# Shared-expert gate/up work moved from the routing phase into the tail of the output-projection block

A Trainium2 kernel in raw Bass, reviewed for correctness before it was run.

## The reference

~~~python
import math
import jax, jax.numpy as jnp
from jax import lax
import numpy as np
D_MODEL = 1024
BATCH = 1
SEQ = 512
DEPTH = 1
CHUNK = 64
PLE_DIM = 256
SG_BLOCK = 128
SG_GROUPS = 4
SG_WIDTH = 512
SG_GROUP_CH = SG_WIDTH // SG_GROUPS
SB_HEADS = 8
SB_HEAD_DIM = 64
SB_WIDTH = SB_HEADS * SB_HEAD_DIM
SB_QBLOCK = 128
IN_SIZES = (SG_WIDTH, SG_WIDTH, SB_WIDTH, SB_WIDTH, SB_WIDTH, D_MODEL, D_MODEL)
IN_PROJ_WIDTH = 2 * SG_WIDTH + 3 * SB_WIDTH + 2 * D_MODEL
IN_SPLITS = (SG_WIDTH, 2 * SG_WIDTH, 2 * SG_WIDTH + SB_WIDTH, 2 * SG_WIDTH + 2 * SB_WIDTH,
             2 * SG_WIDTH + 3 * SB_WIDTH, 2 * SG_WIDTH + 3 * SB_WIDTH + D_MODEL)
N_EXPERTS = 64
N_GROUPS = 8
TOPK_GROUPS = 4
TOP_K = 8
EXPERT_FF = 256
SHARED_FF = 256
ROUTED_SCALE = 2.5
MOE_BLOCK = 128
LN_EPS = 1e-5
DEEPNORM_ALPHA = (2.0 * DEPTH) ** 0.25
DEEPNORM_BETA = (8.0 * DEPTH) ** -0.25
kernel_name = "hybrid_sgmlp_stickbreak_moe_deepnorm"
def layer_norm(x, g, b):
    xf = x.astype(jnp.float32)
    mu = jnp.mean(xf, axis=-1, keepdims=True)
    xc = xf - mu
    var = jnp.mean(jnp.square(xc), axis=-1, keepdims=True)
    y = xc * lax.rsqrt(var + LN_EPS)
    return (y * g.astype(jnp.float32) + b.astype(jnp.float32)).astype(x.dtype)
def spatial_gating(u, v, ln_g, ln_b, w_s, b_s):
    bsz, seq, _ = u.shape
    nb = seq // SG_BLOCK
    v = layer_norm(v, ln_g, ln_b).reshape(bsz, nb, SG_BLOCK, SG_GROUPS, SG_GROUP_CH)
    pos = jnp.arange(SG_BLOCK)
    mask = (pos[None, :] // CHUNK) <= (pos[:, None] // CHUNK)
    w = jnp.where(mask[None], w_s, jnp.zeros_like(w_s))
    s = jnp.einsum('gij,bnjgc->bnigc', w, v) + b_s.T[None, None, :, :, None]
    return u * s.reshape(bsz, seq, SG_WIDTH)
def stick_breaking_attention(q, k, v):
    bsz, seq, _, _ = q.shape
    q = q.transpose(0, 2, 1, 3)
    k = k.transpose(0, 2, 1, 3)
    v = v.transpose(0, 2, 1, 3)
    scale = 1.0 / math.sqrt(SB_HEAD_DIM)
    outs = []
    for blk in range(seq // SB_QBLOCK):
        lo = blk * SB_QBLOCK
        hi = lo + SB_QBLOCK
        z = jnp.einsum('bhqd,bhkd->bhqk', q[:, :, lo:hi], k[:, :, :hi]).astype(jnp.float32) * scale
        t_idx = lo + jnp.arange(SB_QBLOCK)[:, None]
        s_idx = jnp.arange(hi)[None, :]
        causal = s_idx < t_idx
        log_1m = jnp.where(causal, jax.nn.log_sigmoid(-z), 0.0)
        tail = lax.cumsum(log_1m, axis=3, reverse=True) - log_1m
        a = jnp.where(causal, jnp.exp(jax.nn.log_sigmoid(z) + tail), 0.0)
        outs.append(jnp.einsum('bhqk,bhkd->bhqd', a.astype(v.dtype), v[:, :, :hi]))
    o = jnp.concatenate(outs, axis=2)
    return o.transpose(0, 2, 1, 3).reshape(bsz, seq, SB_WIDTH)
def moe_ffn(x, router_w, router_bias, w_gate, w_up, w_down, sh_gate, sh_up, sh_down):
    bsz, seq, dm = x.shape
    n_tok = bsz * seq
    xf = x.reshape(n_tok, dm)
    scores = jax.nn.sigmoid((xf @ router_w).astype(jnp.float32))
    sel = scores + router_bias.astype(jnp.float32)
    grp = jnp.sum(lax.top_k(sel.reshape(n_tok, N_GROUPS, N_EXPERTS // N_GROUPS), 2)[0], axis=-1)
    _, gidx = lax.top_k(grp, TOPK_GROUPS)
    gmask = jnp.any(gidx[:, :, None] == jnp.arange(N_GROUPS)[None, None, :], axis=1)
    emask = jnp.repeat(gmask, N_EXPERTS // N_GROUPS, axis=1)
    _, eidx = lax.top_k(jnp.where(emask, sel, -jnp.inf), TOP_K)
    wsel = jnp.take_along_axis(scores, eidx, axis=1)
    wsel = wsel / jnp.sum(wsel, axis=-1, keepdims=True) * ROUTED_SCALE
    n_assign = n_tok * TOP_K
    flat_e = eidx.reshape(n_assign).astype(jnp.int32)
    flat_tok = jnp.repeat(jnp.arange(n_tok, dtype=jnp.int32), TOP_K)
    flat_w = wsel.reshape(n_assign)
    order = jnp.argsort(flat_e)
    sorted_e = flat_e[order]
    counts = jnp.bincount(flat_e, length=N_EXPERTS).astype(jnp.int32)
    starts = jnp.cumsum(counts) - counts
    padded = (counts + MOE_BLOCK - 1) // MOE_BLOCK * MOE_BLOCK
    pad_ends = jnp.cumsum(padded)
    pad_starts = pad_ends - padded
    dest = pad_starts[sorted_e] + jnp.arange(n_assign, dtype=jnp.int32) - starts[sorted_e]
    n_blocks = n_assign // MOE_BLOCK + N_EXPERTS
    n_rows = n_blocks * MOE_BLOCK
    row_tok = jnp.full((n_rows,), n_tok, jnp.int32).at[dest].set(flat_tok[order])
    row_w = jnp.zeros((n_rows,), jnp.float32).at[dest].set(flat_w[order])
    block_e = jnp.minimum(jnp.searchsorted(pad_ends, jnp.arange(n_blocks, dtype=jnp.int32) * MOE_BLOCK,
                                           side='right'), N_EXPERTS - 1)
    x_pad = jnp.concatenate([xf, jnp.zeros((1, dm), xf.dtype)], axis=0)
    def expert_block(args):
        tok, e = args
        xb = x_pad[tok]
        hb = jax.nn.silu(xb @ w_gate[e]) * (xb @ w_up[e])
        return hb @ w_down[e]
    yb = lax.map(expert_block, (row_tok.reshape(n_blocks, MOE_BLOCK), block_e))
    yb = yb.reshape(n_rows, dm) * row_w[:, None].astype(yb.dtype)
    routed = jax.ops.segment_sum(yb, row_tok, num_segments=n_tok + 1)[:n_tok]
    shared = (jax.nn.silu(xf @ sh_gate) * (xf @ sh_up)) @ sh_down
    return (routed + shared).reshape(bsz, seq, dm)
def setup_inputs(seed: int = 0) -> dict:
    key = jax.random.key(seed)
    ks = jax.random.split(key, 26)
    L = DEPTH
    D = D_MODEL
    def nrm(k, shape, scale):
        return jax.random.normal(k, shape, jnp.float32) * scale
    return {
        "x": nrm(ks[0], (BATCH, SEQ, D), 1.0),
        "p": nrm(ks[1], (DEPTH, BATCH, SEQ, PLE_DIM), 1.0),
        "ln_in_g": 1.0 + nrm(ks[2], (D,), 0.02),
        "ln_in_b": nrm(ks[3], (D,), 0.02),
        "w_in": nrm(ks[4], (L, D, IN_PROJ_WIDTH), D ** -0.5),
        "sg_ln_g": 1.0 + nrm(ks[5], (L, SG_WIDTH), 0.02),
        "sg_ln_b": nrm(ks[6], (L, SG_WIDTH), 0.02),
        "sg_w_s": nrm(ks[7], (L, SG_GROUPS, SG_BLOCK, SG_BLOCK), SG_BLOCK ** -0.5),
        "sg_b_s": 1.0 + nrm(ks[8], (L, SG_GROUPS, SG_BLOCK), 0.1),
        "w_branch_a": nrm(ks[9], (L, SG_WIDTH, D), SG_WIDTH ** -0.5),
        "w_branch_b": nrm(ks[10], (L, SB_WIDTH, D), SB_WIDTH ** -0.5),
        "w_out": nrm(ks[11], (L, D, D), D ** -0.5 * DEEPNORM_BETA),
        "ln1_g": 1.0 + nrm(ks[12], (L, D), 0.02),
        "ln1_b": nrm(ks[13], (L, D), 0.02),
        "router_w": nrm(ks[14], (L, D, N_EXPERTS), D ** -0.5),
        "router_bias": nrm(ks[15], (L, N_EXPERTS), 0.01),
        "moe_w_gate": nrm(ks[16], (L, N_EXPERTS, D, EXPERT_FF), D ** -0.5),
        "moe_w_up": nrm(ks[17], (L, N_EXPERTS, D, EXPERT_FF), D ** -0.5),
        "moe_w_down": nrm(ks[18], (L, N_EXPERTS, EXPERT_FF, D), EXPERT_FF ** -0.5 * DEEPNORM_BETA),
        "sh_w_gate": nrm(ks[19], (L, D, SHARED_FF), D ** -0.5),
        "sh_w_up": nrm(ks[20], (L, D, SHARED_FF), D ** -0.5),
        "sh_w_down": nrm(ks[21], (L, SHARED_FF, D), SHARED_FF ** -0.5 * DEEPNORM_BETA),
        "ple_w_proj": nrm(ks[22], (L, PLE_DIM, D), PLE_DIM ** -0.5 * DEEPNORM_BETA),
        "ple_w_gate": nrm(ks[23], (L, D, D), D ** -0.5),
        "ln2_g": 1.0 + nrm(ks[24], (L, D), 0.02),
        "ln2_b": nrm(ks[25], (L, D), 0.02),
    }
def reference(x, p, ln_in_g, ln_in_b, w_in, sg_ln_g, sg_ln_b, sg_w_s, sg_b_s, w_branch_a, w_branch_b,
              w_out, ln1_g, ln1_b, router_w, router_bias, moe_w_gate, moe_w_up, moe_w_down,
              sh_w_gate, sh_w_up, sh_w_down, ple_w_proj, ple_w_gate, ln2_g, ln2_b):
    bsz, seq, _ = x.shape
    h = layer_norm(x, ln_in_g, ln_in_b)
    for i in range(DEPTH):
        proj = h @ w_in[i]
        u, v_sg, q, k, v_sb, g_a, g_b = jnp.split(proj, IN_SPLITS, axis=-1)
        y_a = spatial_gating(jax.nn.gelu(u), jax.nn.gelu(v_sg), sg_ln_g[i], sg_ln_b[i], sg_w_s[i], sg_b_s[i])
        y_b = stick_breaking_attention(q.reshape(bsz, seq, SB_HEADS, SB_HEAD_DIM),
                                       k.reshape(bsz, seq, SB_HEADS, SB_HEAD_DIM),
                                       v_sb.reshape(bsz, seq, SB_HEADS, SB_HEAD_DIM))
        merged = jax.nn.sigmoid(g_a) * (y_a @ w_branch_a[i]) + jax.nn.sigmoid(g_b) * (y_b @ w_branch_b[i])
        h = layer_norm(DEEPNORM_ALPHA * h + merged @ w_out[i], ln1_g[i], ln1_b[i])
        r = DEEPNORM_ALPHA * h + moe_ffn(h, router_w[i], router_bias[i], moe_w_gate[i], moe_w_up[i],
                                         moe_w_down[i], sh_w_gate[i], sh_w_up[i], sh_w_down[i])
        r = r + jax.nn.sigmoid(r @ ple_w_gate[i]) * (p[i] @ ple_w_proj[i])
        h = layer_norm(r, ln2_g[i], ln2_b[i])
    return h
_drawn_inputs = setup_inputs
def setup_inputs(seed=0):
    import zlib
    import numpy as np
    out = dict(_drawn_inputs(seed))
    spreads = {}
    factors = {'sg_ln_g': 3.49, 'sg_ln_b': 3.434, 'ln2_g': 2.854, 'ln2_b': 2.807}
    for name, (base, spread) in spreads.items():
        noise = np.random.default_rng([zlib.crc32(name.encode()), seed]).standard_normal(out[name].shape)
        drawn = base * np.exp(spread * noise) if base else spread * noise
        out[name] = __import__('jax').numpy.asarray(drawn.astype(out[name].dtype))
    for name, factor in factors.items():
        out[name] = (out[name] * factor).astype(out[name].dtype)
    return out
~~~

## The kernel before

This version passed the check below.

Parts that the change does not touch are left out, as marked.

~~~python
from contextlib import ExitStack
import concourse.bass as bass
from concourse import mybir
P = 128
D = 1024
SEQ = 512
NT = SEQ // P
KD = D // P
SG = 512
SGG = 4
HEADS = 8
HD = 64
NE = 64
NGRP = 8
FF = 256
PLE = 256
LN_EPS = 1e-5
ALPHA = 2.0 ** 0.25
ROUTED_SCALE = 2.5
SLOTS = 96
FAR = 4096.0
HC = 2048
NSPLIT = 4
NRAW = 2
DENSE_PIECES = 26
# ... lines 26 to 30 left out
ALU = mybir.AluOpType
ACT = mybir.ActivationFunctionType
AX = mybir.AxisListType.X
KB = 1024
# ... lines 35 to 123 left out
def set_constants(nc, m, pool, base_set, constants_set):
    nc.gpsimd.memset(m.ident[:], 0.0).then_inc(base_set, 1)
    nc.gpsimd.memset(m.ident_bf[:], 0.0).then_inc(base_set, 1)
    nc.gpsimd.memset(m.future_bf[:], 0.0).then_inc(base_set, 1)
    nc.gpsimd.memset(m.earlier_bf[:], 1.0).then_inc(base_set, 1)
    nc.gpsimd.memset(m.ones_bf[:], 1.0).then_inc(base_set, 1)
    nc.gpsimd.memset(m.lower_grp[:], 1.0).then_inc(base_set, 1)
    nc.gpsimd.memset(m.eps[:], LN_EPS).then_inc(base_set, 1)
    pool.wait_ge(base_set, 7)
    for eye in (m.ident, m.ident_bf):
# ... lines 134 to 149 left out
class NormSemaphores:
    def __init__(self, nc, ctx):
        def sem(name):
            return ctx.enter_context(nc.semaphore(f"norm_{name}"))
# ... lines 154 to 160 left out
class RowNorm:
# ... lines 162 to 169 left out
    def store(self, sp, t, rows):
        sp.wait_ge(self.s.normed, self.before + t + 1)
        sp.dma_start(rows[t * P:(t + 1) * P, :], self.m.x[:, t]).then_inc(self.s.rows_out, 16)
    def stored(self, sp):
        sp.wait_ge(self.s.rows_out, 16 * (self.before + NT))
    def chained(self, dve, ins):
        self.s.links += 1
# ... lines 177 to 183 left out
    def deviate(self, act, t):
        act.wait_ge(self.s.moments, self.before + t + 1)
        deviation(self.nc, self.m, t).then_inc(self.s.rooted, 1)
    def finish(self, dve, t):
        dve.wait_ge(self.s.rooted, self.before + t + 1)
        scale_and_shift(self.nc, self.m, lambda ins: self.chained(dve, ins), t).then_inc(self.s.stats_done, 1)
    def centre(self, act, t):
        m = self.m
        act.wait_ge(self.s.stats_done, self.before + t + 1)
        self.nc.scalar.activation(m.x[:, t], m.x[:, t], ACT.Identity, bias=m.nmr[:, t],
                                  scale=m.rstd[:, t]).then_inc(self.s.scaled, 1)
    def gain(self, dve, t):
        m = self.m
        if t == 0:
            dve.wait_ge(self.s.affine_in, self.affine_count)
        dve.wait_ge(self.s.scaled, self.before + t + 1)
        self.nc.vector.tensor_tensor(m.x[:, t], m.x[:, t], m.ln_g[:], ALU.mult).then_inc(self.s.gained, 1)
    def shift(self, eng, t, unit=None):
        m = self.m
        if t == 0:
            eng.wait_ge(self.s.affine_in, self.affine_count)
        eng.wait_ge(self.s.gained, self.before + t + 1)
        (unit or self.nc.gpsimd).tensor_tensor(m.x[:, t], m.x[:, t], m.ln_b[:], ALU.add).then_inc(self.s.normed, 1)
    def view(self, t):
        b = self.banks[t % len(self.banks)]
        return self.ps[:, b:b + 2].rearrange("p b (k n) -> p (b k) n", n=P)
    def turn(self, pe, t):
        b = self.banks[t % len(self.banks)]
        pe.wait_ge(self.s.normed, self.before + t + 1)
        if t >= len(self.banks):
            pe.wait_ge(self.s.lo_done, self.before + t + 1 - len(self.banks))
        for k in range(KD):
            last = self.nc.tensor.transpose(self.ps[:, b + k // 4, (k % 4) * P:(k % 4 + 1) * P],
                                            self.m.x[:, t, k::KD], self.m.ident[:])
        last.then_inc(self.s.turned, 1)
    def high_part(self, act, t):
        act.wait_ge(self.s.turned, self.before + t + 1)
        self.nc.scalar.activation(self.m.act_hi[:, :, t * P:(t + 1) * P], self.view(t),
                                  ACT.Copy).then_inc(self.s.hi_done, 1)
    def low_part(self, dve, t):
        m = self.m
        dve.wait_ge(self.s.hi_done, self.before + t + 1)
        self.nc.vector.tensor_tensor(m.act_lo[:, :, t * P:(t + 1) * P], self.view(t),
                                     m.act_hi[:, :, t * P:(t + 1) * P].bitcast(F32),
                                     ALU.subtract).then_inc(self.s.lo_done, 1)
def dense_pieces(a):
    def columns(w, k, c, half):
# ... lines 231 to 246 left out
class WeightRing:
    def __init__(self, nc, m, ctx, tag, pieces, raw):
        self.nc, self.m, self.pieces, self.raw = nc, m, pieces, raw
        self.slots = len(raw)
        self.loaded = [ctx.enter_context(nc.semaphore(f"{tag}_loaded{i}")) for i in range(self.slots)]
        self.hi_split = ctx.enter_context(nc.semaphore(f"{tag}_hi_split"))
        self.lo_split = ctx.enter_context(nc.semaphore(f"{tag}_lo_split"))
        self.freed = {}
    def load(self, sp, i):
        if i >= self.slots:
            sp.wait_ge(self.lo_split, i - self.slots + 1)
        dst = self.raw[i % self.slots].rearrange("p (k n) -> p k n", n=512)
        src = self.pieces[i]
# ... lines 260 to 264 left out
    def loads_of(self, i):
        return 16 * sum(1 + isinstance(self.pieces[j], tuple) for j in range(i % self.slots, i + 1, self.slots))
    def split_hi(self, act, i):
        act.wait_ge(self.loaded[i % self.slots], self.loads_of(i))
        if i >= NSPLIT:
            act.wait_ge(*self.freed[i - NSPLIT])
        self.nc.scalar.activation(self.m.w_hi[:, i % NSPLIT], self.raw[i % self.slots],
                                  ACT.Copy).then_inc(self.hi_split, 1)
    def split_lo(self, eng, i, unit=None):
        eng.wait_ge(self.hi_split, i + 1)
        (unit or self.nc.vector).tensor_tensor(self.m.w_lo[:, i % NSPLIT], self.raw[i % self.slots],
                                     self.m.w_hi[:, i % NSPLIT].bitcast(F32),
                                     ALU.subtract).then_inc(self.lo_split, 1)
    def ready(self, pe, i):
        pe.wait_ge(self.lo_split, i + 1)
    def hi(self, i):
        return self.m.w_hi[:, i % NSPLIT].rearrange("p (k n) -> p k n", n=512)
# ... lines 282 to 298 left out
class FirstExperts:
    def __init__(self, nc, m, ctx, a, acc_odd_dram):
        def sem(name):
            return ctx.enter_context(nc.semaphore(f"moe_{name}"))
# ... lines 303 to 316 left out
    def clear(self, pool, q):
        self.nc.gpsimd.memset(self.m.xg[q][:], 0.0).then_inc(self.cleared, 1)
    def store_zeros(self, pool):
        pool.wait_ge(self.cleared, 1)
        for t in range(NT):
            self.nc.gpsimd.dma_start(self.acc_odd[t * P:(t + 1) * P, :], self.m.xg[0][:]).then_inc(self.put[1], 16)
class MergedTurn:
    BANKS = (3, 5)
    def __init__(self, nc, m, ps, ctx):
        self.nc, self.m, self.ps = nc, m, ps
        self.turned, self.hi_done, self.lo_done, self.rows_in = (
            ctx.enter_context(nc.semaphore(f"merged_{n}")) for n in ("turned", "hi_done", "lo_done", "rows_in"))
# ... lines 329 to 331 left out
    def turn(self, pe, t):
        if t >= 2:
            pe.wait_ge(self.lo_done, t - 1)
        b = self.BANKS[t % 2]
        for k in range(KD):
# ... lines 337 to 342 left out
    def low_part(self, dve, t):
        dve.wait_ge(self.hi_done, t + 1)
        self.nc.vector.tensor_tensor(self.m.act_lo[:, :, t * P:(t + 1) * P], self.view(t),
                                     self.m.act_hi[:, :, t * P:(t + 1) * P].bitcast(F32),
                                     ALU.subtract).then_inc(self.lo_done, 1)
def mix_block(nc, m, ps, norm_semaphores, a, h0, ring, merged_turn):
    MAIN, SIDE, Z, TURN, YB = (0, 1), 2, (3, 4), (5, 6), 7
    NA = NT * HEADS
    with ExitStack() as ctx:
        def sem(name):
            return ctx.enter_context(nc.semaphore(f"mix_{name}"))
# ... lines 354 to 365 left out
        chain, base_set, constants_set = sem("chain"), sem("base_set"), sem("constants_set")
        s_norm = norm_semaphores
        norm = RowNorm(nc, m, ps, s_norm, banks=(3, 5))
        for c in range(5):
# ... lines 370 to 374 left out
        SPLIT_AFTER_STEP = {13: (14,), 15: (15,), 16: (16,), 29: (17,), 31: (18, 19)}
        SPLIT_AFTER_GATE = {10: (20,), 11: (21,), 12: (22,)}
# ... lines 377 to 406 left out
        def _(pe):
# ... lines 408 to 443 left out
            for t in range(NT):
                pe.wait_ge(s_norm.lo_done, t + 1)
                rows_unit(t, 0, t)
            pe.wait_ge(small_in, 64)
# ... lines 448 to 656 left out
        def _(dve):
# ... lines 658 to 729 left out
            for t in range(NT):
                copy_out(16 + t, m.vsb[:, t])
            ring.split_lo(dve, 12)
            ring.split_lo(dve, 13)
            for b in range(2):
                last = nc.vector.memset(m.stick[:, b, P:SEQ + 1:P], 1.0)
# ... lines 736 to 748 left out
            for s in range(NA + 3):
# ... lines 750 to 763 left out
                for i in SPLIT_AFTER_STEP.get(s, ()):
                    ring.split_lo(dve, i)
            for t in range(NT):
                dve.wait_ge(yb_hi, t + 1)
# ... lines 768 to 770 left out
            for g in range(8, 16):
                merge(g)
                for i in SPLIT_AFTER_GATE.get(g, ()):
                    ring.split_lo(dve, i)
                if g == 14:
                    ring.split_lo(dve, 23)
                    merged_turn.low_part(dve, 0)
            merged_turn.low_part(dve, 1)
def out_block(nc, m, ps, norm_semaphores, a, h0, h1, ring, merged_turn, routing, early):
    MAIN = (2, 7)
    FIRST = DENSE_PIECES - 4
    with ExitStack() as ctx:
        def sem(name):
            return ctx.enter_context(nc.semaphore(f"out_{name}"))
        summed, added = sem("summed"), sem("added")
        for half in range(2):
            ring.freed[FIRST + half], ring.freed[FIRST + 2 + half] = (summed, 2 * NT - 1), (summed, 2 * NT)
        norm = RowNorm(nc, m, ps, norm_semaphores, banks=(0,))
        block = ctx.enter_context(nc.Block())
        @block.sync
        def _(sp):
            norm.load_affine(sp, a["ln1_g"][0], a["ln1_b"][0])
            routing.load_router(sp)
            early.load_gate_up(sp, Expert(0, 0, 0))
            ring.load(sp, FIRST + 4)
            sp.wait_ge(merged_turn.lo_done, NT)
            early.load_gate_up(sp, Expert(0, 0, 1))
            ring.load(sp, FIRST + 5)
            for t in range(NT):
                norm.store(sp, t, h1)
            norm.stored(sp)
        @block.tensor
        def _(pe):
            for u in range(2 * NT):
                t, c = divmod(u, 2)
                if c == 0:
                    pe.wait_ge(merged_turn.lo_done, t + 1)
                if u >= 2:
                    pe.wait_ge(added, u - 1)
                for kk in range(KD):
                    i = FIRST + 2 * c + kk // 4
                    if t == 0 and kk % 4 == 0:
                        ring.ready(pe, i)
                    last = product3(nc, ps[:, MAIN[u % 2]], m.act_hi[:, kk, t * P:(t + 1) * P],
                                    m.act_lo[:, kk, t * P:(t + 1) * P], ring.hi(i)[:, kk % 4],
                                    ring.lo(i)[:, kk % 4], kk == 0, kk == KD - 1)
                last.then_inc(summed, 1)
                if c == 1:
                    if t + 2 < NT:
                        merged_turn.turn(pe, t + 2)
                    if t >= 1:
                        norm.turn(pe, t - 1)
            norm.turn(pe, NT - 1)
        @block.scalar
        def _(act):
            ring.split_hi(act, FIRST + 2)
            ring.split_hi(act, FIRST + 3)
            for t in range(NT):
                if t + 2 < NT:
                    merged_turn.high_part(act, t + 2)
                if t >= 1:
                    norm.high_part(act, t - 1)
                norm.deviate(act, t)
                norm.centre(act, t)
            routing.split_router_high(act)
            ring.split_hi(act, FIRST + 4)
            ring.split_hi(act, FIRST + 5)
            norm.high_part(act, NT - 1)
        @block.vector
        def _(dve):
            ring.split_lo(dve, FIRST + 2)
            ring.split_lo(dve, FIRST + 3)
            dve.wait_ge(merged_turn.rows_in, 16 * NT)
            for t in range(NT):
                for c in range(2):
                    u = 2 * t + c
                    dve.wait_ge(summed, u + 1)
                    row = m.x[:, t, c * 512:(c + 1) * 512]
                    last = nc.vector.scalar_tensor_tensor(out=row, in0=row, scalar=ALPHA, in1=ps[:, MAIN[u % 2]],
                                                          op0=ALU.mult, op1=ALU.add).then_inc(added, 1)
                dve.wait_ge(added, 2 * t + 2)
                norm.statistics(dve, t)
                if t + 2 < NT:
                    merged_turn.low_part(dve, t + 2)
                norm.finish(dve, t)
                if t >= 1:
                    norm.low_part(dve, t - 1)
                norm.gain(dve, t)
            dve.wait_ge(norm_semaphores.normed, norm.before + NT - 1)
            norm.shift(dve, NT - 1, nc.vector)
            routing.split_router_low(dve)
            ring.split_lo(dve, FIRST + 4)
            ring.split_lo(dve, FIRST + 5)
            norm.low_part(dve, NT - 1)
        @block.gpsimd
        def _(pool):
            for t in range(NT - 1):
                norm.shift(pool, t)
                if t == 1:
                    early.clear(pool, 0)
                    early.store_zeros(pool)
class Routing:
    LOGIT, SCORE, MAIN, POS, ALL = 0, 3, (1, 2), 6, 7
    TURN, SUM = (4, 3), (5, 1)
    GU_PIECE = DENSE_PIECES
    def __init__(self, nc, m, ps, ctx, a, ring, acc_dram, acc_odd_dram):
        def sem(name):
            return ctx.enter_context(nc.semaphore(f"route_{name}"))
        self.nc, self.m, self.ps, self.a, self.ring = nc, m, ps, a, ring
        self.acc, self.acc_odd = acc_dram, acc_odd_dram
        self.router_in, self.down_in = sem("router_in"), sem("down_in")
        self.router_hi, self.router_split, self.logits, self.logits_out, self.logits_turned, self.scored = (
            sem("router_hi"), sem("router_split"), sem("logits"), sem("logits_out"), sem("logits_turned"), sem("scored"))
        self.picked, self.counted, self.peak_ready = sem("picked"), sem("counted"), sem("peak_ready")
        self.gu_sum, self.silu_out, self.h_ready = sem("gu_sum"), sem("silu_out"), sem("h_ready")
        self.turned, self.hT_ready, self.summed, self.acc_ready = (sem("turned"), sem("hT_ready"), sem("summed"),
                                                                   sem("acc_ready"))
        self.chain, self.index_base = sem("chain"), sem("index_base")
        self.links = 0
    def load_router(self, sp):
        m, a = self.m, self.a
        sp.dma_start(m.router[:], a["router_w"][0].rearrange("(p k) n -> p k n", p=P)).then_inc(self.router_in, 16)
        sp.dma_start(m.r_bias[:], a["router_bias"][0].partition_broadcast(P)).then_inc(self.router_in, 16)
    def load_down(self, sp):
        sp.dma_start(self.m.sh_down[:], self.a["sh_w_down"][0].rearrange("(p j) n -> p (j n)", p=P)) \
          .then_inc(self.down_in, 16)
    def set_tags(self, pool):
        nc, m = self.nc, self.m
        for t in range(NT):
            nc.gpsimd.memset(m.tags[:, t, :, 0:1], float(t * P))
            nc.gpsimd.iota(m.tags[:, t, :, 1:2], pattern=[[0, NE], [0, 1]], base=0, channel_multiplier=1,
                           allow_small_or_imprecise_dtypes=True)
            last = nc.gpsimd.memset(m.tags[:, t, :, 2:3], -FAR)
        last.then_inc(self.index_base, 1)
    def store_rows(self, pool, put):
        for t in range(NT):
            pool.wait_ge(self.acc_ready, t + 1)
            self.nc.gpsimd.dma_start(self.acc[t * P:(t + 1) * P, :], self.m.x[:, t]).then_inc(put, 16)
    def score(self, pe):
        nc, m, ps = self.nc, self.m, self.ps
# ... lines 911 to 915 left out
    def turn_scores(self, pe):
# ... lines 917 to 921 left out
        last.then_inc(self.logits_turned, 1)
    def gate_up(self, pe, t):
        nc, m, ps, ring = self.nc, self.m, self.ps, self.ring
        if t >= 2:
# ... lines 926 to 951 left out
    def down(self, pe, t):
# ... lines 953 to 963 left out
        last.then_inc(self.summed, 1)
    def split_router_high(self, act):
        act.wait_ge(self.router_in, 32)
        self.nc.scalar.activation(self.m.r_hi[:], self.m.router[:], ACT.Copy).then_inc(self.router_hi, 1)
    def sigmoid(self, act):
        act.wait_ge(self.logits_turned, 1)
        self.nc.scalar.activation(self.m.score[:],
                                  self.ps[:, self.SCORE, 0:NT * NE].rearrange("p (t e) -> p t e", e=NE),
                                  ACT.Sigmoid).then_inc(self.scored, 1)
    def silu(self, act, t):
        act.wait_ge(self.gu_sum, t + 1)
        self.nc.scalar.activation(self.m.sh_h[:, t], self.ps[:, self.MAIN[t % 2], 0:FF],
# ... lines 976 to 981 left out
    def chained(self, dve, ins):
        self.links += 1
        ins.then_inc(self.chain, 1)
        dve.wait_ge(self.chain, self.links)
    def split_router_low(self, dve):
        m = self.m
        dve.wait_ge(self.router_hi, 1)
# ... lines 989 to 1049 left out
    def place(self, dve):
# ... lines 1051 to 1057 left out
        dve.wait_ge(self.peak_ready, 1)
    def times_up(self, dve, t):
        dve.wait_ge(self.silu_out, t + 1)
        self.nc.vector.tensor_tensor(self.m.sh_h[:, t], self.m.sh_h[:, t], self.ps[:, self.MAIN[t % 2], FF:2 * FF],
# ... lines 1062 to 1068 left out
def experts_block(nc, m, ps, a, h1, acc_dram, acc_odd_dram, CAP, early, routing, embedding):
    GU, HT, XT, Y, TAGS = (0, 1), 2, 3, 5, 7
    LEAD = 2
    LEAD4 = 4
    ROUNDS = -(-SEQ // CAP)
    QUADS = NE // 4
    STORES = NT - 1
    w_down = a["moe_w_down"][0]
    with ExitStack() as ctx:
        def sem(name):
            return ctx.enter_context(nc.semaphore(f"moe_{name}"))
# ... lines 1080 to 1141 left out
        def _(pe):
# ... lines 1143 to 1154 left out
            def turn_x(x):
# ... lines 1156 to 1160 left out
                last.then_inc(x_turned, 1)
            def gate_up(x, half):
                pe.wait_ge(gu_lo, 2 * x.it + half + 1 + 2 * LEAD)
                if half == 0:
# ... lines 1165 to 1188 left out
                        rows, cols = slice(j * CAP, (j + 1) * CAP), slice(j * D + c * 512, j * D + (c + 1) * 512)
                        last = product3(nc, ps[0:CAP, Y + c], m.hT_hi[:, x.b, rows], m.hT_lo[:, x.b, rows],
                                        m.dn_hi[:, x.b, cols], m.dn_lo[:, x.b, cols], j == 0, j == 1)
                last.then_inc(y_sum, 1)
            def body(r):
                with pe.If(r > 0):
                    for q in range(4):
                        locate(Expert(r, 0, q))
                    turn_x(Expert(r, 0, 0))
                def step(x, at=99):
                    if at == 1:
                        pe.wait_ge(routing.acc_ready, NT)
                    if at != 0:
                        turn_h(x.next(-1))
                    gate_up(x, 0)
                    if not -4 <= at <= -1:
                        locate(x.next(4))
                    gate_up(x, 1)
                    if at != -1:
                        turn_x(x.next(1))
                    if at != 0:
                        down(x.next(-1))
                all_experts(pe, r, step)
                turn_h(Expert(r, QUADS - 1, 3))
                down(Expert(r, QUADS - 1, 3))
            routing.score(pe)
            routing.turn_scores(pe)
            routing.gate_up(pe, 0)
            routing.gate_up(pe, 1)
            routing.count(pe)
            routing.gate_up(pe, 2)
            locate(Expert(0, 0, 0))
            locate(Expert(0, 0, 1))
            routing.gate_up(pe, 3)
            locate(Expert(0, 0, 2))
            locate(Expert(0, 0, 3))
            routing.turn_h(pe, 0)
            routing.turn_h(pe, 1)
            for t in range(NT):
                routing.down(pe, t)
                if t + 2 < NT:
                    routing.turn_h(pe, t + 2)
            turn_x(Expert(0, 0, 0))
            rounds(pe, body)
            embedding.tensor(pe)
        @block.scalar
        def _(act):
            def split(x, half):
                act.wait_ge(gu_in[x.b][half], 32 * x.turn2)
                act.wait_ge(gu_sum if half else half_used, x.it - 2 + 1 + LEAD)
                nc.scalar.activation(m.w_hi[:, 2 * x.b + half], m.gu_raw[:, 2 * x.b + half],
                                     ACT.Copy).then_inc(gu_hi, 1)
            def split_down(x):
                act.wait_ge(dn_in[x.b], 16 * x.turn2)
                act.wait_ge(y_sum, x.it - 2 + 1 + LEAD)
                nc.scalar.activation(m.dn_hi[:, x.b], m.dn_raw[:, x.b], ACT.Copy).then_inc(dn_hi, 1)
            def split_x(x):
                act.wait_ge(x_turned, x.it + 1 + LEAD4)
                nc.scalar.activation(m.xgT_hi[:, x.b].rearrange("p (c n) -> p c n", c=2), x_banks(),
                                     ACT.Copy).then_inc(x_hi, 1)
            def silu(x):
                act.wait_ge(gu_sum, x.it + 1 + LEAD)
                nc.scalar.activation(m.silu[0:CAP, x.b], ps[0:CAP, GU[x.b], 0:FF], ACT.Silu).then_inc(silu_out, 1)
            def split_hT(x):
                act.wait_ge(h_turned, x.it + 1)
# ... lines 1254 to 1256 left out
                act.wait_ge(put[x.b], 16 * (x.turn2 + STORES))
                nc.scalar.activation(m.y[x.b][0:CAP].rearrange("p (c n) -> p c n", n=512), ps[0:CAP, Y:Y + 2],
                                     ACT.Copy,
                                     scale=m.found[0:CAP, bass.ds(x.e, 1), 1:2].rearrange("p o c -> p (o c)")) \
                  .then_inc(y_ready, 1)
            def body(r):
                with act.If(r > 0):
                    for q in range(2):
                        split(Expert(r, 0, q), 0)
                        split(Expert(r, 0, q), 1)
                    split_x(Expert(r, 0, 0))
                def step(x, at=99):
                    if at != 0:
                        split_hT(x.next(-1))
                    if at not in (0, -1):
                        split(x.next(1), 0)
                        split(x.next(1), 1)
                    silu(x)
                    if at != -1:
                        split_x(x.next(1))
                    split_down(x)
                    if at != 0:
                        scale_y(x.next(-1))
                all_experts(act, r, step)
                split_hT(Expert(r, QUADS - 1, 3))
                scale_y(Expert(r, QUADS - 1, 3))
            act.sem_inc(y_ready, LEAD)
            split(Expert(0, 0, 0), 0)
            routing.sigmoid(act)
            split(Expert(0, 0, 0), 1)
            for t in range(NT):
                routing.silu(act, t)
            split(Expert(0, 0, 1), 0)
            routing.copy_hT(act, 0)
            routing.copy_hT(act, 1)
            split(Expert(0, 0, 1), 1)
            routing.copy_hT(act, 2)
            routing.copy_hT(act, 3)
            split_x(Expert(0, 0, 0))
            rounds(act, body)
            embedding.scalar(act)
        @block.vector
        def _(dve):
            def one_hot(x):
                dve.wait_ge(located, x.it - 1 + LEAD)
                nc.vector.tensor_tensor(m.onehot[:, x.b],
                                        m.slots[:, bass.ds(x.r * CAP, CAP)].unsqueeze(1).to_broadcast([P, NT, CAP]),
                                        m.slot_of[:, :, bass.ds(x.e, 1)].to_broadcast([P, NT, CAP]),
                                        ALU.is_equal).then_inc(hot_ready, 1)
            def find(x):
                dve.wait_ge(located, x.it + 1 + LEAD)
                nc.vector.tensor_reduce(m.found[0:CAP, bass.ds(x.e, 1), :].rearrange("p o c -> p (o c)"),
                                        ps[0:CAP, TAGS, 0:6].rearrange("p (c x) -> p c x", x=3),
                                        AX, ALU.add).then_inc(found, 1)
                dve.wait_ge(found, x.it + 1 + LEAD)
                dve.wait_ge(x_turned, x.it - 4 + 1 + LEAD4)
                nc.vector.tensor_scalar(m.get_idx[x.q][0:CAP],
                                        m.found[0:CAP, bass.ds(x.e, 1), 0:1].rearrange("p o c -> p (o c)"),
# ... lines 1315 to 1328 left out
            def split_x(x):
                dve.wait_ge(x_hi, x.it + 1)
                nc.vector.tensor_tensor(m.xgT_lo[:, x.b].rearrange("p (c n) -> p c n", c=2), x_banks(),
                                        m.xgT_hi[:, x.b].bitcast(F32).rearrange("p (c n) -> p c n", c=2),
                                        ALU.subtract).then_inc(x_lo, 1)
            def times_up(x):
                dve.wait_ge(silu_out, x.it + 1)
                nc.vector.tensor_tensor(m.h[0:CAP, x.b], m.silu[0:CAP, x.b], ps[0:CAP, GU[x.b], FF:2 * FF],
                                        ALU.mult).then_inc(h_ready, 1)
            def split_hT(x):
# ... lines 1339 to 1341 left out
            def body(r):
# ... lines 1343 to 1351 left out
                def step(x, at=99):
                    if at != 0:
                        split_hT(x.next(-1))
                    if at not in (0, -1):
                        split(x.next(1), 0)
                    if not -4 <= at <= -1:
                        find(x.next(4))
                    if at not in (0, -1):
                        split(x.next(1), 1)
                    times_up(x)
                    if at != -1:
                        split_x(x.next(1))
                    if at == 0:
                        dve.wait_ge(put[0], 16 * NT)
                    split_down(x)
                    if at != -1:
                        put_list(x)
                    if not -5 <= at <= -1:
                        one_hot(x.next(5))
                all_experts(dve, r, step)
                split_hT(Expert(r, QUADS - 1, 3))
                put_list(Expert(r, QUADS - 1, 3))
            dve.sem_inc(found, LEAD)
            dve.sem_inc(x_lo, LEAD)
            dve.sem_inc(h_ready, LEAD)
            dve.sem_inc(gu_lo, 2 * LEAD)
            dve.sem_inc(dn_lo, LEAD)
            dve.sem_inc(hT_lo, LEAD)
            dve.sem_inc(located, LEAD)
            routing.copy_logits(dve)
            routing.pick(dve)
            routing.times_up(dve, 0)
            routing.weigh(dve)
            routing.place(dve)
            routing.times_up(dve, 1)
            one_hot(Expert(0, 0, 0))
            one_hot(Expert(0, 0, 1))
            find(Expert(0, 0, 0))
            one_hot(Expert(0, 0, 2))
            find(Expert(0, 0, 1))
            one_hot(Expert(0, 0, 3))
            routing.times_up(dve, 2)
            routing.times_up(dve, 3)
            find(Expert(0, 0, 2))
            find(Expert(0, 0, 3))
            one_hot(Expert(0, 0, 4))
            dve.wait_ge(gu_lo, 2 + 2 * LEAD)
            split(Expert(0, 0, 1), 0)
            routing.add_rows(dve, 0)
            split(Expert(0, 0, 1), 1)
            for t in range(1, NT):
                routing.add_rows(dve, t)
            split_x(Expert(0, 0, 0))
            rounds(dve, body)
            embedding.vector(dve)
        @block.gpsimd
        def _(pool):
            last_token = pool.to_reg(SEQ - 1)
            def gather(x, clear=4):
# ... lines 1411 to 1413 left out
                pool.wait_ge(cleared, clear)
                nc.gpsimd.indirect_dma_start(out=m.xg[x.q][0:CAP], out_offset=None, in_=h1,
                                             in_offset=bass.IndirectOffsetOnAxis(ap=m.get_idx[x.q][0:CAP], axis=0),
                                             bounds_check=last_token, oob_is_err=False).then_inc(got[x.q], 16)
            def scatter(x):
# ... lines 1419 to 1422 left out
                pool.wait_ge(cleared, 4)
                nc.gpsimd.indirect_dma_start(out=(acc_dram, acc_odd_dram)[x.b],
                                             out_offset=bass.IndirectOffsetOnAxis(ap=m.put_idx[x.b][0:CAP], axis=0),
                                             in_=m.y[x.b][0:CAP], in_offset=None, bounds_check=last_token,
                                             oob_is_err=False, compute_op=ALU.add).then_inc(put[x.b], 16)
            def split(x, half):
                pool.wait_ge(gu_hi, 2 * x.it + half + 1)
                nc.gpsimd.tensor_tensor(m.w_lo[:, 2 * x.b + half], m.gu_raw[:, 2 * x.b + half],
                                        m.w_hi[:, 2 * x.b + half].bitcast(F32), ALU.subtract).then_inc(gu_lo, 1)
            def body(r):
# ... lines 1433 to 1458 left out
            rounds(pool, body)
            embedding.gpsimd(pool)
class Embedding:
    MAIN, TURN, PT = (0, 1), (3, 5), (2, 7)
    def __init__(self, nc, m, ps, ctx, norm_semaphores, a, acc_dram, acc_odd_dram, out):
        def sem(name):
            return ctx.enter_context(nc.semaphore(f"ple_{name}"))
        self.nc, self.m, self.ps, self.a, self.norm_semaphores = nc, m, ps, a, norm_semaphores
        self.acc, self.out = (acc_dram, acc_odd_dram), out
        w = a["ple_w_gate"][0].rearrange("(p k) n -> p k n", p=P)
# ... lines 1469 to 1472 left out
        self.p_turned, self.pT_ready, self.p_sum, self.p_out = sem("p_turned"), sem("pT_ready"), sem("p_sum"), sem("p_out")
        self.row_sum, self.turned, self.hi_done, self.lo_done = (sem("row_sum"), sem("turned"), sem("hi_done"),
                                                                 sem("lo_done"))
        self.summed, self.gate_ready, self.gate_used, self.added = (sem("summed"), sem("gate_ready"),
                                                                    sem("gate_used"), sem("added"))
    def begin(self):
        self.norm = RowNorm(self.nc, self.m, self.ps, self.norm_semaphores)
    def turned_view(self, t):
        b = self.TURN[t % 2]
# ... lines 1482 to 1489 left out
    def sync(self, sp):
# ... lines 1491 to 1501 left out
        self.norm.stored(sp)
    def gpsimd(self, pool):
        nc, m = self.nc, self.m
        pool.sem_inc(self.scattered, 1)
        self.ring.split_lo(pool, 0, nc.gpsimd)
        for t in range(NT):
            pool.wait_ge(self.rows_in[t], 32)
            nc.gpsimd.tensor_tensor(m.x[:, t], m.x[:, t], m.x_odd[t // 2][:, t % 2], ALU.add).then_inc(self.row_sum, 1)
        for t in range(NT - 1):
            self.norm.shift(pool, t)
    def tensor(self, pe):
        nc, m, ps, ring, MAIN = self.nc, self.m, self.ps, self.ring, self.MAIN
        def turn(t):
            pe.wait_ge(self.row_sum, t + 1)
            if t >= 2:
                pe.wait_ge(self.lo_done, t - 1)
            b = self.TURN[t % 2]
            for k in range(KD):
# ... lines 1520 to 1543 left out
        for u in range(2 * NT):
# ... lines 1545 to 1549 left out
            if c == 0:
                pe.wait_ge(self.lo_done, t + 1)
            for kk in range(KD):
                i = 2 * c + kk // 4
# ... lines 1554 to 1589 left out
    def vector(self, dve):
        nc, m, ps, ring = self.nc, self.m, self.ps, self.ring
        def low_part(t):
            dve.wait_ge(self.hi_done, t + 1)
            nc.vector.tensor_tensor(m.act_lo[:, :, t * P:(t + 1) * P], self.turned_view(t),
                                    m.act_hi[:, :, t * P:(t + 1) * P].bitcast(F32),
                                    ALU.subtract).then_inc(self.lo_done, 1)
        for t in range(NT):
            for c in range(2):
                dve.wait_ge(self.p_sum, 2 * t + c + 1)
                nc.vector.tensor_copy(m.pp[:, t, c * 512:(c + 1) * 512], ps[:, self.MAIN[c]]).then_inc(self.p_out, 1)
            if t == 2:
                dve.wait_ge(ring.lo_split, 1)
                ring.split_lo(dve, 1)
        low_part(0)
# ... lines 1605 to 1607 left out
        for t in range(NT):
# ... lines 1609 to 1622 left out
            self.norm.gain(dve, t)
        dve.wait_ge(self.norm_semaphores.normed, self.norm.before + NT - 1)
        self.norm.shift(dve, NT - 1, nc.vector)
def encoder_block(nc, a, out, CAP=SLOTS):
    h0 = nc.dram_tensor("h0_rows", [SEQ, D], F32, kind="Internal").ap()
    h1 = nc.dram_tensor("h1_rows", [SEQ, D], F32, kind="Internal").ap()
    acc_dram = nc.dram_tensor("residual_rows", [SEQ, D], F32, kind="Internal").ap()
    acc_odd_dram = nc.dram_tensor("odd_rows", [SEQ, D], F32, kind="Internal").ap()
    m = Memory(nc, (nc.sbuf_base + 31) // 32 * 32, CAP)
    with ExitStack() as ctx:
        ps = ctx.enter_context(nc.psum_tensor("ps", [P, 8, 512], F32))
# ... lines 1634 to 1642 left out
_INS = ["x", "p", "ln_in_g", "ln_in_b", "w_in", "sg_ln_g", "sg_ln_b", "sg_w_s", "sg_b_s", "w_branch_a", "w_branch_b",
        "w_out", "ln1_g", "ln1_b", "router_w", "router_bias", "moe_w_gate", "moe_w_up", "moe_w_down", "sh_w_gate",
        "sh_w_up", "sh_w_down", "ple_w_proj", "ple_w_gate", "ln2_g", "ln2_b"]
def kernel(**inputs):
# ... lines 1647 to 1652 left out
    for name in _INS:
        v = _np.ascontiguousarray(inputs[name])
        arrays[f"in_{name}"] = v
        args[name] = nc.dram_tensor(f"in_{name}", v.shape, _mybir.dt.from_np(v.dtype), kind="ExternalInput").ap()
    out = nc.dram_tensor("out_h", [1, SEQ, D], F32, kind="ExternalOutput").ap()
# ... lines 1658 to 1661 left out
~~~

## The change

The change fills idle time at the end of `out_block`. The router split and the splits of the two shared-expert weight pieces (`FIRST + 4`, `FIRST + 5`) run before the last row tile is normalised, with the last low split moved to GpSimd. TensorE then computes the shared expert's gate and up product for token tile 0 while it waits for the last norm. `experts_block` is reordered to match: `silu(0)` and `times_up(0)` come first, and `gate_up(2)` moves ahead of `count`.

~~~diff
--- before.py
+++ after.py
@@ -819,23 +819,28 @@
                     if t + 2 < NT:
                         merged_turn.turn(pe, t + 2)
                     if t >= 1:
                         norm.turn(pe, t - 1)
+            ring.ready(pe, FIRST + 4)
+            ring.ready(pe, FIRST + 5)
+            pe.wait_ge(norm_semaphores.lo_done, norm.before + 1)
+            routing.gate_up(pe, 0)
             norm.turn(pe, NT - 1)
         @block.scalar
         def _(act):
             ring.split_hi(act, FIRST + 2)
             ring.split_hi(act, FIRST + 3)
             for t in range(NT):
                 if t + 2 < NT:
                     merged_turn.high_part(act, t + 2)
+                if t == NT - 1:
+                    routing.split_router_high(act)
+                    ring.split_hi(act, FIRST + 4)
+                    ring.split_hi(act, FIRST + 5)
                 if t >= 1:
                     norm.high_part(act, t - 1)
                 norm.deviate(act, t)
                 norm.centre(act, t)
-            routing.split_router_high(act)
-            ring.split_hi(act, FIRST + 4)
-            ring.split_hi(act, FIRST + 5)
             norm.high_part(act, NT - 1)
         @block.vector
         def _(dve):
             ring.split_lo(dve, FIRST + 2)
@@ -843,8 +848,11 @@
             dve.wait_ge(merged_turn.rows_in, 16 * NT)
             for t in range(NT):
                 for c in range(2):
                     u = 2 * t + c
+                    if u == 2 * NT - 1:
+                        routing.split_router_low(dve)
+                        ring.split_lo(dve, FIRST + 4)
                     dve.wait_ge(summed, u + 1)
                     row = m.x[:, t, c * 512:(c + 1) * 512]
                     last = nc.vector.scalar_tensor_tensor(out=row, in0=row, scalar=ALPHA, in1=ps[:, MAIN[u % 2]],
                                                           op0=ALU.mult, op1=ALU.add).then_inc(added, 1)
@@ -857,19 +865,18 @@
                     norm.low_part(dve, t - 1)
                 norm.gain(dve, t)
             dve.wait_ge(norm_semaphores.normed, norm.before + NT - 1)
             norm.shift(dve, NT - 1, nc.vector)
-            routing.split_router_low(dve)
-            ring.split_lo(dve, FIRST + 4)
-            ring.split_lo(dve, FIRST + 5)
             norm.low_part(dve, NT - 1)
         @block.gpsimd
         def _(pool):
             for t in range(NT - 1):
                 norm.shift(pool, t)
                 if t == 1:
                     early.clear(pool, 0)
                     early.store_zeros(pool)
+            pool.wait_ge(ring.lo_split, FIRST + 5)
+            ring.split_lo(pool, FIRST + 5, nc.gpsimd)
 class Routing:
     LOGIT, SCORE, MAIN, POS, ALL = 0, 3, (1, 2), 6, 7
     TURN, SUM = (4, 3), (5, 1)
     GU_PIECE = DENSE_PIECES
@@ -1212,12 +1219,11 @@
                 turn_h(Expert(r, QUADS - 1, 3))
                 down(Expert(r, QUADS - 1, 3))
             routing.score(pe)
             routing.turn_scores(pe)
-            routing.gate_up(pe, 0)
             routing.gate_up(pe, 1)
+            routing.gate_up(pe, 2)
             routing.count(pe)
-            routing.gate_up(pe, 2)
             locate(Expert(0, 0, 0))
             locate(Expert(0, 0, 1))
             routing.gate_up(pe, 3)
             locate(Expert(0, 0, 2))
@@ -1280,12 +1286,13 @@
                 all_experts(act, r, step)
                 split_hT(Expert(r, QUADS - 1, 3))
                 scale_y(Expert(r, QUADS - 1, 3))
             act.sem_inc(y_ready, LEAD)
+            routing.silu(act, 0)
             split(Expert(0, 0, 0), 0)
             routing.sigmoid(act)
             split(Expert(0, 0, 0), 1)
-            for t in range(NT):
+            for t in range(1, NT):
                 routing.silu(act, t)
             split(Expert(0, 0, 1), 0)
             routing.copy_hT(act, 0)
             routing.copy_hT(act, 1)
@@ -1377,11 +1384,11 @@
             dve.sem_inc(gu_lo, 2 * LEAD)
             dve.sem_inc(dn_lo, LEAD)
             dve.sem_inc(hT_lo, LEAD)
             dve.sem_inc(located, LEAD)
+            routing.times_up(dve, 0)
             routing.copy_logits(dve)
             routing.pick(dve)
-            routing.times_up(dve, 0)
             routing.weigh(dve)
             routing.place(dve)
             routing.times_up(dve, 1)
             one_hot(Expert(0, 0, 0))
~~~

## The check

The check is the build for the chip, then a run in the instruction-level simulator with its race detector on. The run must end, and the outputs must be finite and agree with the reference within bounds. The ways it can end:

A. it passes
B. a data race: two accesses to the same memory (SBUF, PSUM or DRAM) that nothing orders, a PSUM bank conflict among them
C. a semaphore race: a wait that different increments can meet, or an increment or clear that is not ordered with a wait and can change what the wait sees
D. deadlock or hang: instructions wait on each other for ever, whether the build finds the cycle, the simulator stops, or the run times out
E. NaN or inf turns up in an output or on the way
F. wrong values: finite, but they differ from the reference by more than the check allows
G. a read of memory that was never written or still holds another tile's data, or an access out of bounds
H. the build refuses the kernel: no space, an operand or instruction that the hardware rules do not allow, or a check of the builder such as low-precision accumulation
I. the chip stops the program with an error

## The review, before the run

**PSUM banks in `out_block` (highest risk).** `MAIN = (2, 7)` holds the projection sums. `MergedTurn.BANKS = (3, 5)` takes two banks each, so 3 to 6. The norm is built with `banks=(0,)`, and `view` reads `self.ps[:, b:b + 2]`, so it owns banks 0 and 1. `turn` confirms this by writing `b + k // 4` for k = 0..7. All eight banks are therefore in use.

The moved `routing.gate_up(pe, 0)` targets `Routing.MAIN = (1, 2)`. Its body is partly left out, but `silu` and `times_up` read `self.MAIN[t % 2]`, so tile 0's result belongs in bank 1. That is the upper half of the norm's transpose area.

**What orders bank 1.** At u = 7 TensorE issues `norm.turn(pe, 2)`, which fills banks 0 and 1. ScalarE reads both in `norm.high_part(act, 2)` and VectorE reads both in `norm.low_part(dve, 2)`, in their t = 3 trips. Before `gate_up(0)`, TensorE waits only for these:

- `ring.ready(FIRST + 4)` and `ring.ready(FIRST + 5)`, that is `lo_split` at 27 and 28.
- `pe.wait_ge(norm_semaphores.lo_done, norm.before + 1)`, which is tile 0's low part.

None of them covers tile 2's readers. ScalarE issues both `split_hi` calls before `high_part(act, 2)`. VectorE issues `split_lo(FIRST + 4)` before the u = 7 sum, well ahead of `low_part(dve, 2)`. GpSimd's `split_lo(FIRST + 5)` depends only on those splits. So `lo_split` can reach 28 with both reads of bank 1 still to come, and the matmul write is unordered with them. Protection needs `lo_done` at `before + 3`, and the wait is two short.

**Same bank, second fault.** `norm.turn(pe, NT - 1)` follows `gate_up(0)`. It waits for `lo_done` at `before + 3`, then writes transposes over banks 0 and 1. `silu(0)` runs only in `experts_block`, so even with lucky timing it reads tile 3's transposed rows instead of the gate sums. The numbers would be wrong had the race not been reported first. In the old order `gate_up(0)` ran after the block had ended, when bank 1 was free.

**Deadlock.**
- `split_hi(26)` and `split_hi(27)` wait for `summed` at 7, which u = 6 gives. u = 6 needs `added` at 5, from tile 2's first half.
- VectorE's early `split_router_low` needs `router_hi`, which ScalarE gives after `centre(2)`. That needs `stats_done` for tile 2, already issued.
- u = 7 needs `added` at 6, and this does not depend on the new splits.
- Final `turn(3)` needs `low_part(2)` and `shift(3)`, and neither waits for `gate_up(0)`.

No cycle was found.

**Ring counts.** GpSimd waits for `lo_split` at `FIRST + 5` = 27, so pieces 0 to 26 are split before it adds the 28th; the two incrementing engines are ordered. Slots 26 % 4 = 2 and 27 % 4 = 3 held pieces 22 and 23, whose last reader is u = 6 (`summed` 7). `ring.load` waits for `lo_split` 25 and 26, both from the opening splits. Safe.

**Experts block.** `gu_sum` reaches 1 in the previous block, so `silu(0)` and `times_up(0)` cannot stall. `gate_up(2)` reuses bank 1 after a guard whose body is left out; that guard is presumably tile 0's `h_ready`, now given early. `gate_up(3)` stays after `count`, so `place` can still proceed.

**Operands and numerics.** GpSimd's subtract touches only SBUF and the same form is used by `Embedding.gpsimd`. Tile 0 of `act_hi`/`act_lo` is complete at `lo_done` `before + 1`. The Trainium skill's PSUM page says accesses to one bank and quadrant by different engines must be guarded by bank, even at different columns; here the columns overlap as well.

**Least trusted place:** `routing.gate_up(pe, 0)` before `norm.turn(pe, NT - 1)`, on bank 1.

A 3%, B 80%, C 2%, D 3%, E 1%, F 8%, G 2%, H 1%, I 0%

Forecast: B

## The result

The version failed with a data race.

~~~text
PsumBankConflict: PSUM bank conflict (core 0): PE WRITE(ps) and the earlier Activation READ(ps) both use PSUM bank 1, partitions 0-31, and nothing orders them: the earlier instruction is Activation instruction #190 and engine PE is only synchronized with Activation instructions through #189. Two engines may not access one 2048-byte PSUM bank within the same 32-partition quadrant at the same time, reads included and whether or not their bytes overlap (here partitions 0-127 on Activation and 0-127 on PE): the bank is one single-ported RAM per partition and the hardware does not arbitrate. On trn2 the NEFF runs to completion and NRT reports TRAINIUM_NC_ERROR_TYPE_PSUM_COLLISION (NRT_EXEC_COMPLETED_WITH_ERR, code 1004), a colliding read can return corrupted data and a colliding Activation or DVE write is mostly dropped; measured for every pairing of a PE write, an Activation read or write and a DVE read or write in one block, clean across quadrants and across banks. Order the two with a semaphore wait, or put them on different banks. (neuron-cc's scheduler fences such pairs, in a pass concourse does not run; Tile serializes the accesses to each PSUM bank.)
Prior Instruction I-3078 : ACT Activation wait:S[norm_turned]>=7 out=[dt.float32r@act_hi_52_set+256:[[4096, 128], [512, 8], [1, 128]]] in=[dt.float32@ps_set:[[4096, 128], [1, 1024]], 0, 1, 0] func=ActivationFunctionType.Copy  update:S[norm_hi_done]++1
Current Instruction I-3007 :  PE Matmult wait:S[norm_lo_done]>=5 out=[dt.float32@ps_set+512:[[4096, 128], [1, 512]]] in=[dt.float32r@w_hi_50_set+4096:[[8192, 128], [1, 512]], dt.float32r@act_hi_52_set:[[4096, 128], [1, 128]]] start_tensor_calc=True stop_tensor_calc=False tile_size=(128, 128) tile_position=(0, 0) 
~~~

## The repair

A later version passed the same check. Against the failing version:

~~~diff
--- before.py
+++ after.py
@@ -871,19 +871,19 @@
         def _(pool):
             for t in range(NT - 1):
                 norm.shift(pool, t)
                 if t == 1:
                     early.clear(pool, 0)
                     early.store_zeros(pool)
             pool.wait_ge(ring.lo_split, FIRST + 5)
             ring.split_lo(pool, FIRST + 5, nc.gpsimd)
 class Routing:
-    LOGIT, SCORE, MAIN, POS, ALL = 0, 3, (1, 2), 6, 7
+    LOGIT, SCORE, MAIN, POS, ALL = 0, 3, (5, 2), 6, 7
     TURN, SUM = (4, 3), (5, 1)
     GU_PIECE = DENSE_PIECES
     def __init__(self, nc, m, ps, ctx, a, ring, acc_dram, acc_odd_dram):
         def sem(name):
             return ctx.enter_context(nc.semaphore(f"route_{name}"))
         self.nc, self.m, self.ps, self.a, self.ring = nc, m, ps, a, ring
         self.acc, self.acc_odd = acc_dram, acc_odd_dram
         self.router_in, self.down_in = sem("router_in"), sem("down_in")
         self.router_hi, self.router_split, self.logits, self.logits_out, self.logits_turned, self.scored = (
~~~

## Why

**The fault.** `out_block` now calls `routing.gate_up(pe, 0)` while the norm's transpose banks are still in use. The norm is built with `banks=(0,)`, and `view` takes `self.ps[:, b:b + 2]`, so it owns PSUM banks 0 and 1. `Routing` sets `LOGIT, SCORE, MAIN, POS, ALL = 0, 3, (1, 2), 6, 7`, so `MAIN` is `(1, 2)` and tile 0's gate and up sums go to bank 1. The message confirms this: the matmul's output is `ps_set+512`, and 512 fp32 values are one bank.

**Reading the two instructions.**
- The matmul waits for `norm_lo_done` at 5. The code writes `pe.wait_ge(norm_semaphores.lo_done, norm.before + 1)`, so `norm.before` is 4.
- The Activation waits for `norm_turned` at 7, which is `before + t + 1` with t = 2. It writes `act_hi_52_set+256`, which is 2 · 128. It is therefore `norm.high_part(act, 2)`, reading 1024 elements, banks 0 and 1.

**Order of events.** In the trip u = 7, TensorE issues `norm.turn(pe, 2)`, which fills banks 0 and 1. Then it waits for `lo_split` at 27 and 28 and `lo_done` at 5.

The last of these adds nothing. `norm.turn(pe, 2)` had already waited for `before + t + 1 - len(self.banks)`, which is 6. The wait covers tile 0's operands, not the bank.

On ScalarE the trip t = 3 runs `split_router_high`, `split_hi` for `FIRST + 4`, `split_hi` for `FIRST + 5`, then `high_part(2)`. Through `hi_split`, GpSimd's last low split and `lo_split` at 28, TensorE is ordered after `split_hi(act, FIRST + 5)` and no further. That instruction stands directly before `high_part(2)` in ScalarE's code, which fits the message's "through #189" and "#190".

VectorE's `norm.low_part(dve, 2)` reads bank 1 too and is equally unordered. The tool named only the ScalarE read.

**A second fault in the same place.** `norm.turn(pe, NT - 1)` follows `gate_up(0)` on the same engine and writes tile 3's transposes over banks 0 and 1. `silu(0)` and `times_up(0)` read the sums only in `experts_block`. Raising the wait to `norm.before + 3` would order both readers of tile 2, but tile 0's sums would still be overwritten before they are read (not run).

**The repair.** One value changes: `MAIN` becomes `(5, 2)`, so tiles 0 and 2 use bank 5. In `out_block` the last users of bank 5 before `gate_up(0)` are `MergedTurn`'s tile 3 (`BANKS = (3, 5)`, t % 2 = 1) and its two readers. VectorE's `merged_turn.low_part` waits for `hi_done`, so `lo_done` at 4 comes after both reads. TensorE already waits for that count: `pe.wait_ge(merged_turn.lo_done, t + 1)` at t = 3, before u = 6. No write after `gate_up(0)` in the block touches bank 5, so the transposes of tile 3 no longer overwrite the sums.

One line therefore removes both the conflict and the overwrite. It is a cure and does not merely silence the check. The moved splits, the GpSimd split and the reordering in `experts_block` stay as they were, and that version passes, so they were not at fault.

**Not settled.** No run shows the overwrite by itself. Bank 5 is also in `SUM = (5, 1)`, presumably the output banks of `Routing.down`. The ordering against `Routing.down` lies in lines left out, and only the passing run speaks for it.

## On a chip

Yes. The Trainium skill's PSUM page says a TensorE write and a ScalarE or VectorE read of one bank and quadrant at the same time raise `PSUM_COLLISION` and can corrupt the read, so tile 2's split rows are at risk whenever the two overlap. Even without an overlap, the code has tile 3's transposes replace tile 0's gate and up sums before `silu(0)` reads them (not run on a chip).

## The review in hindsight

The review was right, in letter and in cause. The deciding step was to list every owner of the eight banks and find that tile 0's result belongs to bank 1, "the upper half of the norm's transpose area".

It then asked which readers the new waits cover: "None of them covers tile 2's readers." It followed ScalarE's order, with both `split_hi` calls before `high_part(act, 2)`, and concluded that `lo_split` can reach 28 with both reads still to come. The message names that same ScalarE read and that same matmul. The arithmetic "the wait is two short" also holds: 5 was waited for, and 7 covers tile 2.

It went on to the overwrite by `norm.turn(pe, NT - 1)`. That matters for judging a repair, because a longer wait alone would leave it. The passing version changes the bank, which is consistent with this.

Its ring counts and its search for a deadlock are borne out by the repaired version, which keeps those lines and passes. No real flaw was found.

## What to carry to other kernels

When work moves into an earlier phase, list the owner of every PSUM bank in the new phase, including transpose areas that span two banks from one base index. For each bank the moved work writes, find the last read or write on every other engine and check that a wait reaches that exact tile. A wait that proves the operands ready need not cover the output bank. Then check what the same engine writes to the bank before the moved result is read: a longer wait in front of the moved work does not cure a later overwrite, so check that the chosen bank stays untouched until the result has been read.
